# A change to a kernel

A Trainium2 kernel in raw Bass. Each change is traced through the code before it is run; then its result is given, and at the end why.

## The inputs

From the reference program:

~~~python
D_MODEL = 1024
BATCH = 1
SEQ = 512
DEPTH = 1
DEC_BATCH = 8
DEC_SEQ = 4
PAST_LEN = 4096
PAGE_SIZE = 128
ML_HEADS = 4
ML_DK = 128
ML_DV = 128
GLA_HEADS = 4
GLA_DK = 64
GLA_DV = 128
GLA_RANK = 16
GLA_TAU = 16.0
MIX_WIDTH = ML_HEADS * ML_DV + GLA_HEADS * GLA_DV
CHUNK = 64
N_MEM = 256
XA_HEADS = 4
XA_DH = D_MODEL // XA_HEADS
D_FF = 2816
EPS = 1e-6
IN_SIZES = (ML_HEADS * ML_DK, ML_HEADS * ML_DK, ML_HEADS * ML_DV, ML_HEADS, ML_HEADS, ML_HEADS * ML_DV,
            GLA_HEADS * GLA_DK, GLA_HEADS * GLA_DK, GLA_HEADS * GLA_DV, GLA_RANK, GLA_HEADS * GLA_DV)
D_IN = sum(IN_SIZES)
kernel_name = 'hymba_mlstm_gla_macaron_memxattn_step'
~~~

The reference program's inputs, by name, type and shape:

~~~text
x_prompt: float32 [1, 512, 1024]
x_sample: float32 [8, 4, 1024]
mem_prompt: float32 [1, 256, 1024]
cache_mem_k: float32 [1, 8, 256, 4, 256]
cache_mem_v: float32 [1, 8, 256, 4, 256]
state_mlstm_c: float32 [1, 8, 4, 128, 128]
state_mlstm_n: float32 [1, 8, 4, 128]
state_mlstm_m: float32 [1, 8, 4]
state_gla_s: float32 [1, 8, 4, 64, 128]
ffn1_norm_g: float32 [1, 1024]
ffn1_w_gate: float32 [1, 1024, 2816]
ffn1_w_up: float32 [1, 1024, 2816]
ffn1_w_down: float32 [1, 2816, 1024]
mix_norm_g: float32 [1, 1024]
w_in: float32 [1, 1024, 3608]
mlstm_b_i: float32 [1, 4]
mlstm_b_f: float32 [1, 4]
mlstm_out_g: float32 [1, 512]
gla_w_a2: float32 [1, 16, 256]
gla_b_a: float32 [1, 256]
gla_out_g: float32 [1, 512]
w_out: float32 [1, 1024, 1024]
xattn_norm_g: float32 [1, 1024]
mem_norm_g: float32 [1, 1024]
xattn_w_q: float32 [1, 1024, 1024]
xattn_w_k: float32 [1, 1024, 1024]
xattn_w_v: float32 [1, 1024, 1024]
xattn_w_o: float32 [1, 1024, 1024]
ffn2_norm_g: float32 [1, 1024]
ffn2_w_gate: float32 [1, 1024, 2816]
ffn2_w_up: float32 [1, 1024, 2816]
ffn2_w_down: float32 [1, 2816, 1024]
final_norm_g: float32 [1024]
~~~

## The kernel

This version passes the check below. Parts that the changes do not touch are left out, as marked.

~~~python
import concourse.bass as bass
from concourse import mybir
from contextlib import ExitStack
D = 1024
ND = D // 128
TP, B, TS = 512, 8, 4
NS = B * TS
T = TP + NS
HT = T // 2
FF = 2816
NF = FF // 128
H, DK, DV, GK = 4, 128, 128, 64
# ... lines 13 to 20 left out
COL_MQ, COL_MI, COL_MF, COL_MO, COL_GQ, COL_GA, COL_GG = 0, 1536, 1540, 1544, 2056, 3080, 3096
# ... lines 22 to 29 left out
HALF = UNIT // 2
F32, F32R = mybir.dt.float32, mybir.dt.float32r
ALU, ACT, AX = mybir.AluOpType, mybir.ActivationFunctionType, mybir.AxisListType
def build(nc, a, o):
    ctx = ExitStack()
    with ctx:
        sems = {}
        def sem(name):
            if name not in sems:
                sems[name] = ctx.enter_context(nc.semaphore(name))
            return sems[name]
# ... lines 41 to 56 left out
        AT_SLOTS = AT_W - 4 * 4 * HALF
        AT_RING = AT_SLOTS + 10 * 4 * HALF
        slots, p = at("slots", [128, 10, HALF], AT_SLOTS)
# ... lines 60 to 99 left out
        cols, p = at("cols", [128, NC, 3, H], p)
# ... lines 101 to 275 left out
        P1, P2, P3, P4, P5, P6, P7, W11, W12, W21, W22 = range(11)
        N_PLAIN = 4
        COMBO = {P1: 0, P2: 2, P3: 1, P4: 6, P5: 3, P6: 5, P7: 4}
        SLOT = {P1: 0, P6: 0, P3: 1, P2: 1, P4: 2, P7: 3, P5: 4, W11: 0, W12: 1, W22: 2, W21: 3}
        CHUNKS = ((0, 4), (8, 3), (14, 4))
        JOBS = []
        for n in range(2):
            for c, (k0, nq) in enumerate(CHUNKS):
                for t in range(nq):
                    if t or not c:
                        JOBS.append(("gate", n, c, t))
                    JOBS.append(("up", n, c, t))
                if c + 1 < len(CHUNKS):
                    JOBS.append(("gate", n, c + 1, 0))
                JOBS += [("down", n, c, m) for m in range(4)]
                if c + 1 < len(CHUNKS):
                    pass
        N_JOB = len(JOBS) // 2
        SEQ, GROUPS = [], []
        for n in range(2):
            base_ = len(SEQ)
            for J in range(N_JOB * n, N_JOB * n + N_PLAIN):
                SEQ += [(J, W11), (J, W21), (J, W12), (J, W22)]
            pairs = [(k, k + 1) for k in range(base_, base_ + 4 * N_PLAIN, 2)]
            for J in range(N_JOB * n + N_PLAIN, N_JOB * (n + 1)):
                k = len(SEQ)
                if J == N_JOB * n + N_PLAIN:
                    SEQ += [(J, P1)]
                elif JOBS[J][0] == "down" and JOBS[J - 1][0] == "up":
                    SEQ += [(J - 1, P3), (J, P1)]
                else:
                    SEQ += [(J, P1), (J - 1, P3)]
                pairs += [(k,)] if J == N_JOB * n + N_PLAIN else [(k, k + 1)]
                k = len(SEQ)
                SEQ += [(J, P6), (J, P5), (J, P7), (J, P2), (J, P4)]
                pairs += [(k, k + 1), (k + 2, k + 3), (k + 4,)]
            pairs += [(len(SEQ),)]
            SEQ += [(N_JOB * (n + 1) - 1, P3)]
            GROUPS += pairs
        N_PROD = len(SEQ) // 2
        AT = {jp: i for i, jp in enumerate(SEQ)}
        assert N_JOB % 2 == 0 and N_PROD == 7 * N_JOB - 3 * N_PLAIN
        RING_AT = (0, 0)
        CHAIN = [k for k in range(len(SEQ)) if SEQ[k][1] in (P1, P6, P7)]
        CHAIN_NO = {SEQ[k]: q for q, k in enumerate(CHAIN)}
        def plain(J):
            return J % N_JOB < N_PLAIN
        def nth(J):
            return J // N_JOB * (N_JOB - N_PLAIN) + J % N_JOB - N_PLAIN + 1
        N_NTH = N_JOB - N_PLAIN
        TILE_NO, SILU_NO, q = {}, {}, 0
        for J in range(2 * N_JOB):
            for m in range(2):
                if plain(J) and (JOBS[J][0], m) != ("up", 1):
                    TILE_NO[J, m] = len(TILE_NO) + 1
            if JOBS[J][0] == "gate":
                SILU_NO[J] = (q + 1, q + (1 if plain(J) else 2))
                q = SILU_NO[J][1]
        def gate_of_quad(J):
            return max(j for j in range(J + 1) if JOBS[j][0] == "gate" and JOBS[j][1:] == JOBS[J][1:])
        def half_size(J):
            return 128 * (CHUNKS[JOBS[J][2]][1] if JOBS[J][0] == "down" else 4)
        GROUPS = [g for pair_ in GROUPS for g in
                  ([pair_] if len({half_size(SEQ[k][0]) for k in pair_}) == 1 else [(k,) for k in pair_])]
        GROUP_OF = {k: g for g in range(len(GROUPS)) for k in GROUPS[g]}
        G_FIRST = [GROUP_OF[N_PROD * n] for n in range(2)] + [len(GROUPS)]
        def quad_of(J):
            return NF // 2 * JOBS[J][1] + CHUNKS[JOBS[J][2]][0] // 2 + JOBS[J][3]
        SUM_NO = {}
        for k in range(len(SEQ)):
            if SEQ[k][1] in (P1, P2):
                SUM_NO[SEQ[k][0], P6 if SEQ[k][1] == P1 else P3] = len(SUM_NO) + 1
# ... lines 348 to 353 left out
        def two(a_, b_):
            stop = b_ + 1 if b_ > a_ else b_ - 1
            return slice(a_, stop if stop >= 0 else None, b_ - a_)
        def sources(g):
            q = [slot_of(*SEQ[k]) for k in GROUPS[g]]
            hs = half_size(SEQ[GROUPS[g][0]][0])
            if len(q) == 1:
                return slots[:, q[0], 0:hs]
            return slots[:, two(q[0], q[1]), 0:hs]
        def ring_part(g, part):
            q = [ring_slot(k) for k in GROUPS[g]]
            hs = half_size(SEQ[GROUPS[g][0]][0])
# ... lines 366 to 370 left out
        def y_bank(J):
            return x_bank(J) + (2 if JOBS[J][0] == "down" else 1)
        def z_bank(J):
            return x_bank(J) + (1 if JOBS[J][0] == "down" else 2)
        def bank_of(J, p_):
            return x_bank(J) if p_ in (P1, P6, P7, P4) else y_bank(J) if p_ in (P5, P3) else z_bank(J)
        def part_of(J, p_):
            if p_ == P7:
                return part3[:, :]
            return parts[:, J % 2, (1 if p_ == P1 else 0) if JOBS[J][0] != "down" else (0 if p_ == P1 else 1), :]
        def adders_to(J):
            return sum(JOBS[j][0] != "gate" and not plain(j) for j in range(J + 1))
        def all_adders():
            return adders_to(2 * N_JOB - 1)
# ... lines 385 to 391 left out
        gate = [by_row(a["ffn1_w_gate"]), by_row(a["ffn2_w_gate"])]
        up = [by_row(a["ffn1_w_up"]), by_row(a["ffn2_w_up"])]
        down = [by_row(a["ffn1_w_down"]), by_row(a["ffn2_w_down"])]
        def last_up(n):
            return max(J for J in range(N_JOB * n, N_JOB * (n + 1)) if JOBS[J][0] == "up")
        LAST_UP = CHUNKS[-1][1] - 1
        mem_k_out = o["mem_k"][0, 0].rearrange("(mb p) h d -> p mb (h d)", p=128)
        mem_v_out = o["mem_v"][0, 0].rearrange("(mb p) h d -> p mb (h d)", p=128)
        block = ctx.enter_context(nc.Block())
        @block.sync
        def _(sp):
            raw_ready = [sem(f"raw_ready{n}") for n in range(4)]
            lo_done = sem("lo_done")
            sp.dma_start(const[:, 0:C_LEVEL], a["consts"][:, 0:C_LEVEL]).then_inc(sem("const_in"), 16)
            for c in range(NC):
                sp.dma_start(xp_nat[:, c, :], a["x_prompt"][0, c * L:(c + 1) * L, :]).then_inc(sem(f"x_in{c}"), 16)
            def load(slot, src, free):
                if free is not None:
                    sp.wait_ge(lo_done, free)
                kts, cols = src.shape[1], src.shape[2]
                dst = raw[slot][:, 0:kts * cols].rearrange("p (k c) -> p k c", k=kts)
                sp.dma_start(dst, src).then_inc(raw_ready[slot], 16)
            def load_job(J):
                kind, n, c, t = JOBS[J]
                k0, nq = CHUNKS[c]
                b_, nk = 5 * (J % 2), half_size(J) // 128
                if kind == "down":
                    src = [down[n][:, k0:k0 + 2 * nq, 128 * (2 * t + m):128 * (2 * t + m) + 128] for m in range(2)]
                else:
                    src = [(gate if kind == "gate" else up)[n][:, :, 128 * (k0 + t + nq * m):128 * (k0 + t + nq * m) + 128]
                           for m in range(2)]
                def block(q):
                    return slots[:, b_ + q, 0:128 * nk].rearrange("p (k c) -> p k c", c=128)
                if n and J % N_JOB < 2:
                    sp.wait_ge(lo_done, N_UNIT)
                if plain(J):
                    for q, (m, h), name in ((0, (0, 0), "main"), (3, (1, 0), "main"), (1, (0, 1), "job"), (2, (1, 1), "job")):
                        if J % N_JOB >= 2:
                            sp.wait_ge(sem("prod_lo"), below(J - 2, {0: W11, 3: W21, 1: W12, 2: W22}[q]))
                        sp.dma_start(block(q), src[m][:, h * nk:(h + 1) * nk, :]).then_inc(sem(f"{name}_in{J % 2}"), 16)
                    return
                if plain(J - 2):
                    sp.wait_ge(sem("prod_lo"), below(J - 2, W21))
                else:
                    sp.wait_ge(sem("prod_lo"), max(below(J - 2, P5), below(J - 2, P7)))
                for q in (3, 4):
                    sp.dma_start(block(q), src[1][:, 0:nk, :]).then_inc(sem(f"left_in{J % 2}"), 16)
                if plain(J - 2):
# ... lines 440 to 450 stand in the diff
            def load_blocks(w, u0, bodies, col, step=512):
                with sp.Fori(0, bodies) as i:
                    for k in range(4):
                        load((u0 + k) % 4, w[:, :, bass.ds(i * step + (col + 128 * k), 128)], i * 4 + (u0 + k - 3))
            def load_first(u, src):
                J = N_JOB - 1
                if u == 0:
                    sp.wait_ge(sem("prod_lo"), max(below(J, P5), below(J, P7)))
                if u == 1:
                    sp.wait_ge(sem("prod_lo"), below(J, P6))
                    sp.wait_ge(sem("slot_sums"), SUM_NO[J, P3])
                if u == 2:
                    sp.wait_ge(sem("prod_lo"), max(below(J, P3), below(J, P4)))
                if u == 3:
                    sp.wait_ge(sem("prod_mm"), N_PROD)
                if src is not None:
                    load(u, src, None)
            for J in range(N_JOB):
# ... lines 469 to 472 left out
            sp.dma_start(gate_unit[:, :, :], w_in[:, :, COL_MI:COL_MI + 128]).then_inc(sem("gate_i_in"), 16)
            sp.wait_ge(sem("gate_i_in"), 16)
            sp.dma_start(gate_unit[:, :, 32:32 + H], w_in[:, :, COL_MF:COL_MF + H])\
              .then_inc(raw_ready[(U_IN + 1) % 4], 16)
            for k in range(8):
                src = w_in[:, :, COL_GQ + 128 * k:COL_GQ + 128 * k + 128]
                if k < 2:
                    load_first(Z_GQ + k, src)
                else:
                    load((Z_GQ + k) % 4, src, Z_GQ + k - 3)
# ... lines 483 to 491 left out
            for J in range(N_JOB, 2 * N_JOB):
                load_job(J)
            for c in range(NC):
                sp.wait_ge(sem("y_act"), c + 1)
                sp.wait_ge(sem("y_dve"), c + 1)
                sp.dma_start(o["y_prompt"][0, c * L:(c + 1) * L, :], yf_tok[:, c, :]).then_inc(sem("y_out"), 16)
            sp.wait_ge(sem("y_act"), NC + 1)
            sp.wait_ge(sem("y_dve"), NC + 1)
            sp.dma_start(o["y_sample"].rearrange("b t d -> (b t) d"), yf_s[:, :]).then_inc(sem("y_out"), 16)
            sp.wait_ge(sem("y_out"), 16 * (NC + 1))
        @block.gpsimd
        def _(pool):
            steps = [0]
            def link(ins):
                steps[0] += 1
                ins.then_inc(sem("pool_chain"), 1)
                pool.wait_ge(sem("pool_chain"), steps[0])
            pool.wait_ge(sem("x_in3"), 16)
            pool.dma_start(const[:, C_LEVEL:], a["consts"][:, C_LEVEL:]).then_inc(sem("small_in"), 16)
            pool.dma_start(sel[:, :, :], a["sel"].rearrange("h (k p) -> h k p", k=H)).then_inc(sem("small_in"), 16)
            pool.dma_start(a2w[:, :], a["gla_w_a2"][0]).then_inc(sem("small_in"), 16)
            pool.dma_start(gate_b[0:H, :], a["mlstm_b_i"].rearrange("a h -> h a")).then_inc(sem("small_in"), 16)
# ... lines 514 to 534 stand in the diff
            pool.wait_ge(sem("norm_inv"), 2)
            pool.memset(lv_acc[:, :, :, :], 0.0).then_inc(sem("zeros_set"), 1)
            c_in = a["state_mlstm_c"][0].rearrange("b h k v -> h k b v")
            s_in = a["state_gla_s"][0].rearrange("b (p r) k v -> p (r k) b v", r=2)
            c_out = o["mlstm_c_s"][0].rearrange("b h k v -> h k b v")
            s_out = o["gla_s_s"][0].rearrange("b (p r) k v -> p (r k) b v", r=2)
            pool.wait_ge(sem("pe_unit"), U_IN + NZ)
            pool.wait_ge(sem("rows_made"), 1)
            for h in range(H):
                pool.dma_start(ring[:, h, :, :], c_in[h]).then_inc(sem("state_in"), 16)
            pool.wait_ge(sem("levels_done"), 1)
            pool.dma_start(s_nrow[:, :], a["state_mlstm_n"][0].rearrange("b h k -> (b h) k"))\
                .then_inc(sem("n_in"), 16)
            for pr in range(2):
                pool.dma_start(gla_ring[:, pr, :, :], s_in[pr]).then_inc(sem("gla_in"), 16)
            pool.memset(s_st[64:128, 0:H:2, :], 0.0).then_inc(sem("zeros_set"), 1)
# ... lines 551 to 589 left out
            def load_cache(src, b, buf):
                pool.dma_start(kv[buf][:, :, :], src[0, b].rearrange("(mb p) h d -> p mb (h d)", p=128))\
# ... lines 592 to 601 left out
            pool.wait_ge(sem("mem_kT_mm"), 2)
            pool.wait_ge(sem("k_stored"), 16)
            load_cache(a["cache_mem_k"], 3, K_BUF[3])
            for b in range(4, B):
                pool.wait_ge(sem("kT_mm"), 4 * (b - 3))
                load_cache(a["cache_mem_k"], b, K_BUF[b])
            pool.wait_ge(sem("kT_mm"), 4 * 5)
            load_cache(a["cache_mem_v"], 0, V_BUF[0])
            pool.wait_ge(sem("sc_mm"), NC)
            pool.wait_ge(sem("q_padded"), 1)
            for b in range(1, 4):
                load_cache(a["cache_mem_v"], b, V_BUF[b])
            for b in range(4, 7):
                pool.wait_ge(sem("kT_mm"), 4 * (b + 2))
                load_cache(a["cache_mem_v"], b, V_BUF[b])
# ... lines 617 to 624 stand in the diff
            pe_unit, evac = sem("pe_unit"), sem("evac")
            steps = [0]
            def link(ins):
                steps[0] += 1
                ins.then_inc(sem("act_chain"), 1)
                act.wait_ge(sem("act_chain"), steps[0])
            def split(u0, i=0, per=0):
                act.wait_ge(raw_ready[u0 % 4], 16 * (u0 // 4 + 1) + i * (4 * per))
                if u0 < 2:
                    act.wait_ge(sem("prod_mm"), 1 + max(k for k in range(N_PROD) if ring_slot(k) in ((1, 2), (3, 4))[u0]))
                else:
                    act.wait_ge(pe_unit, i * per + (u0 - 1))
                act.activation(w_hi[u0 % 2][:, :], raw[u0 % 4][:, :], ACT.Copy).then_inc(sem("hi_done"), 1)
            def square(r, src, ready, value, i=0, per=0):
                act.wait_ge(ready, value)
                if r >= 2:
                    act.wait_ge(sem("acc_done"), i * per + (r - 1))
                act.activation(sq[r % 2][:, :], src, ACT.Square).then_inc(sem("sq_done"), 1)
# ... lines 643 to 653 left out
                   .then_inc(sem("xnh_done"), 1)
            act.dma_start(xs_nat[:, :], a["x_sample"].rearrange("b t d -> (b t) d")).then_inc(sem("xs_in"), 16)
            rows_of = [("ffn1_norm_g", G_FFN1, 8), ("mix_norm_g", G_MIX, 8), ("xattn_norm_g", G_XA, 8),
                       ("ffn2_norm_g", G_FFN2, 8), ("final_norm_g", G_FIN, 8),
                       ("mem_norm_g", G_MEM, 8), ("mlstm_out_g", G_ML, 4), ("gla_out_g", G_GLA, 4), ("gla_b_a", G_BA, 2)]
            for name, g, n in rows_of:
                src = a[name] if name == "final_norm_g" else a[name][0]
                act.dma_start(gain_rows[g:g + n, :], src.rearrange("(n p) -> n p", p=128))\
                    .then_inc(sem("gains_in"), 16)
            act.preload_act_table_set(LOG_EXP)
            def x_square(c):
                n = L if c < NC else NS
                src = xp_nat[:, c, :] if c < NC else xs_nat[:, :]
                link(act.activation(x_junk[0:n, :], src, ACT.Square, accum_out=x_ss[0:n, c:c + 1]))
            def split_hi(g):
# ... lines 669 to 681 stand in the diff
                    act.wait_ge(sem("prod_mm"), last_ - 4)
                elif last_ >= N_PROD:
                    act.wait_ge(pe_unit, N_UNIT - (1 if last_ - N_PROD < 2 else 0))
                act.activation(ring_part(g, 0), sources(g), ACT.Copy).then_inc(sem("prod_hi"), 1)
            def xs_hi_of(n, j, part):
                lo, hi = ((0, 3), (3, 7))[part]
                act.wait_ge(sem("xf_made"), 16 * n + 4 * j + (1, 4)[part])
                act.activation(xs_hi[:, lo:hi, j, :], xf8[:, lo + 1:hi + 1, :], ACT.Copy).then_inc(sem("xs_hi_done"), 1)
            def plain_silu(J):
                act.wait_ge(sem("tile_read"), TILE_NO[J, 1])
                act.activation(gt[:, :, :], gt[:, :, :], ACT.Silu).then_inc(sem("silu_done"), 1)
            def product_done(k):
                J, p_ = SEQ[k]
                kind, n, c, t = JOBS[J]
                if p_ in (P1, P6, P7):
                    act.wait_ge(sem("prod_mm"), k + 1)
                    if nth(J) > 2 and p_ != P7:
                        act.wait_ge(sem("fs_read"), nth(J) - 2)
                    if nth(J) > 1 and p_ == P7:
                        act.wait_ge(sem("c22_read"), nth(J) - 1)
                    act.activation(part_of(J, p_), ps[:, x_bank(J), 0:HT], ACT.Copy, scale=-1.0 if p_ == P7 else 1.0)\
                       .then_inc(sem("part_made"), 1)
                if p_ == P4 and kind == "gate":
# ... lines 705 to 708 left out
            def gate_rest(J):
                act.wait_ge(sem("fs_read"), nth(J))
# ... lines 711 to 719 left out
            def tile_done(J, m):
                n, d = JOBS[J][1], 2 * JOBS[J][3] + m
                if n == 0:
                    norm_hi(G_MIX, d, sem("fs_read"), nth(J))
                    square(d, x[:, d, :], sem("fs_read"), nth(J))
                else:
                    square(24 + d, x[:, d, :], sem("fs_read"), nth(J))
            def kind_at(k, p_, kind):
                return 0 <= k < 2 * N_PROD and SEQ[k][1] == p_ and JOBS[SEQ[k][0]][0] == kind
            def ffn(n):
                first, end, after = N_PROD * n, N_PROD * (n + 1), N_PROD * n + 4 * N_PLAIN
                act.preload_act_table(ACT.Silu)
                for k in range(first, end + 4):
                    J = SEQ[k][0] if k < after else None
                    if first <= k < end and k >= after:
                        product_done(k)
                    if kind_at(k, P3, "up") and SEQ[k][0] == last_up(n):
                        h_hi(SEQ[k][0], 0)
                        h_hi(SEQ[k][0], 1)
                    if k + 5 < end:
# ... lines 740 to 742 left out
                    if k < after:
                        if (k - first) % 4 == 3 and JOBS[J][0] == "gate":
# ... lines 745 to 748 left out
                    if k - first in (8, 16):
                        h_hi(N_JOB * n + (k - first) // 4 - 1, 0)
                        h_hi(N_JOB * n + (k - first) // 4 - 1, 1)
                    if n == 0 and k == end - 1:
                        split(U_IN)
                    if after <= k - 5 < end and kind_at(k - 5, P3, "gate"):
                        gate_rest(SEQ[k - 5][0])
                    if after <= k - 3 < end and kind_at(k - 3, P3, "up") and SEQ[k - 3][0] != last_up(n):
                        h_hi(SEQ[k - 3][0], 0)
                    if after <= k - 5 < end and kind_at(k - 5, P3, "up") and SEQ[k - 5][0] != last_up(n):
                        h_hi(SEQ[k - 5][0], 1)
                    for m in range(2):
                        if first <= k - 1 - 2 * m < end - 1 and kind_at(k - 1 - 2 * m, P3, "down")\
# ... lines 762 to 784 left out
            J = N_JOB - 1
# ... lines 786 to 821 left out
            def kv_evac(n):
                act.wait_ge(pe_unit, U_KV + 4 * n + 4)
                dst, q = (mem_k_nat, mem_v_nat)[n // 2], 2 * (B_KV[n] % 4)
                cols = slice(512 * (n % 2), 512 * (n % 2) + 512)
                act.activation(dst[:, 0, cols], ps[:, q, :], ACT.Copy, scale=mem_r[:, 0, 0:1])
                act.activation(dst[:, 1, cols], ps[:, q + 1, :], ACT.Copy, scale=mem_r[:, 0, 1:2]).then_inc(evac, 1)
# ... lines 828 to 844 left out
            for k in range(NZ):
# ... lines 846 to 867 left out
                if k == S_ROWS:
                    act.wait_ge(sem("rows_made"), 1)
                    for dst, src, scale in ((R_WI, R_WI, 1.0), (R_EM, R_M, -1.0), (R_WL, R_WL, 1.0)):
                        act.activation(rows[:, dst, :], rows[:, src, :], ACT.Exp, scale=scale)\
# ... lines 872 to 880 left out
            def key_tokens(c):
# ... lines 882 to 884 left out
                for h in range(H):
                    ins = act.activation(kw_tok[:, h, :], ps[:, 4, h * DK:(h + 1) * DK], ACT.Copy,
                                         scale=cols[:, c, 1, h:h + 1])
# ... lines 888 to 1046 left out
        @block.vector
        def _(dve):
# ... lines 1049 to 1058 left out
            def add_square(r):
# ... lines 1060 to 1063 left out
                else:
                    dve.wait_ge(sem("acc_done"), r)
                    dve.tensor_tensor(acc[:, :], acc[:, :], sq[r % 2][:, :], ALU.add).then_inc(sem("acc_done"), 1)
# ... lines 1067 to 1072 left out
            link(dve.memset(acc[:, TP:T], 0.0))
            for c in range(NC):
                if c == 3:
                    dve.wait_ge(sem("gain_mm"), 1)
                    dve.tensor_copy(gains[:, :], ps[:, 0, 256:256 + N_GAIN])
                    dve.tensor_copy(x[:, :, TP:T], ps[:, 0, 0:ND * NS].rearrange("p (d t) -> p d t", d=ND))\
                       .then_inc(sem("xs_made"), 1)
                dve.wait_ge(sem("xT_mm"), c + 1)
                dve.tensor_copy(x[:, 4:8, c * L:(c + 1) * L], ps[:, 2 * c + 1, :].rearrange("p (d t) -> p d t", d=4))\
                   .then_inc(sem("x_dve"), 1)
            def split_lo(g):
                dve.wait_ge(sem("prod_hi"), g + 1)
                dve.tensor_tensor(ring_part(g, 1), sources(g), ring_part(g, 0).bitcast(F32), ALU.subtract)\
                   .then_inc(sem("prod_lo"), 1)
                for k in GROUPS[g]:
                    J, p_ = SEQ[k]
# ... lines 1089 to 1095 stand in the diff
                        dve.wait_ge(sem("prod_lo"), g + 1)
# ... lines 1097 to 1102 stand in the diff
                dve.wait_ge(sem("xs_hi_done"), 8 * n + 2 * j + part + 1)
                dve.tensor_tensor(xs_lo[:, lo:hi, j, :], xf8[:, lo + 1:hi + 1, :], xs_hi[:, lo:hi, j, :].bitcast(F32),
                                  ALU.subtract).then_inc(sem("xs_lo_done"), 1)
            def negative_sum(buf, out, a_, b_):
                return dve.scalar_tensor_tensor(out=buf[:, out], in0=buf[:, a_], scalar=-1.0, in1=buf[:, b_],
                                                op0=ALU.mult, op1=ALU.subtract)
            def xf_of(n, gain, j):
                if j or n:
                    dve.wait_ge(sem("xs_lo_done"), 8 * n + 2 * j)
                dve.scalar_tensor_tensor(out=xf8[:, 1::-1, :], in0=halves(x[:, j, :]),
                                         scalar=gains[:, gain + j:gain + j + 1], in1=rhalf, op0=ALU.mult, op1=ALU.mult)
                dve.scalar_tensor_tensor(out=xf8[:, 3:1:-1, :], in0=halves(x[:, j + 4, :]),
                                         scalar=gains[:, gain + j + 4:gain + j + 5], in1=rhalf, op0=ALU.mult, op1=ALU.mult)\
                   .then_inc(sem("xf_made"), 1)
            def xf_sums(n, j):
                dve.wait_ge(sem("xf_made"), 16 * n + 4 * j + 1)
# ... lines 1119 to 1126 left out
            def plain_out(J, m):
                b_ = x_bank(J) + 2 * m
                dve.wait_ge(sem("prod_mm"), AT[J, (W12, W22)[m]] + 1)
                if JOBS[J][0] == "gate":
                    dve.tensor_tensor(two_of(gt, m), ps[:, b_:b_ + 2, 0:HT], rhalf, ALU.mult).then_inc(sem("tile_read"), 1)
                else:
                    dve.tensor_tensor(two_of(hf8, m), ps[:, b_:b_ + 2, 0:HT], two_of(gt, m), ALU.mult)\
# ... lines 1134 to 1138 left out
            def evac_left(J):
                dve.wait_ge(sem("part_made"), CHAIN_NO[J, P6] + 1)
                xt = x_pair(JOBS[J][3])[:, 0:2, :]
                link(dve.scalar_tensor_tensor(out=xt, in0=parts[:, J % 2, :, :], scalar=0.5, in1=xt,
                                              op0=ALU.mult, op1=ALU.add))
            def evac_c22(J):
                kind = JOBS[J][0]
                Y = ps[:, y_bank(J), 0:HT]
                dve.wait_ge(sem("part_made"), CHAIN_NO[J, P7] + 1)
                dve.wait_ge(sem("prod_mm"), AT[J, P5] + 1)
                if kind == "down":
                    xt = x_pair(JOBS[J][3])[:, 3, :]
                    link(dve.tensor_tensor(part3[:, :], part3[:, :], Y, ALU.subtract))
                    ins = dve.scalar_tensor_tensor(out=xt, in0=part3[:, :], scalar=0.5, in1=xt, op0=ALU.mult, op1=ALU.add)
                else:
                    ins = dve.tensor_tensor((gt if kind == "gate" else hf8)[:, 2, :], part3[:, :], Y, ALU.subtract)
                ins.then_inc(sem("c22_read"), 1)
            def evac_x(J, k):
                kind, X = JOBS[J][0], ps[:, x_bank(J), 0:HT]
                if kind == "gate":
                    return
                dve.wait_ge(sem("prod_mm"), k + 1)
                if kind == "down":
                    xt = x_pair(JOBS[J][3])[:, 2, :]
                    dve.scalar_tensor_tensor(out=xt, in0=X, scalar=-0.5, in1=xt, op0=ALU.mult, op1=ALU.add)\
# ... lines 1164 to 1168 left out
            def evac_fs(J, k):
                kind, q = JOBS[J][0], x_bank(J) + 1
                FS = ps[:, q:q + 2, 0:HT]
                dve.wait_ge(sem("prod_mm"), k + 1)
                if kind == "down":
                    xt = x_pair(JOBS[J][3])[:, 0:2, :]
                    dve.scalar_tensor_tensor(out=xt, in0=FS, scalar=0.5, in1=xt, op0=ALU.mult, op1=ALU.add)\
                       .then_inc(sem("fs_read"), 1)
                else:
                    dve.wait_ge(sem("part_made"), CHAIN_NO[J, P6] + 1)
                    dve.tensor_tensor((gt if kind == "gate" else hf8)[:, 0:2, :], FS, parts[:, J % 2, :, :], ALU.add)\
                       .then_inc(sem("fs_read"), 1)
            def h_of(J):
                dve.wait_ge(sem("fs_read"), nth(J))
# ... lines 1183 to 1199 left out
            def final_gain(q, d, lo, hi):
                dve.tensor_scalar(yf[:, d, lo:hi], x[:, d, lo:hi], gains[:, G_FIN + d:G_FIN + d + 1], None, ALU.mult)\
                   .then_inc(sem("yf_done"), q)
            def tile_done(J, m):
                n, d = JOBS[J][1], 2 * JOBS[J][3] + m
                dve.wait_ge(sem("fs_read"), nth(J))
                if n == 0:
                    norm_lo(1, G_MIX, d)
                    add_square(d)
                else:
                    final_gain(1, d, 0, T)
                    add_square(24 + d)
            def kind_at(k, p_, kind):
                return 0 <= k < 2 * N_PROD and SEQ[k][1] == p_ and JOBS[SEQ[k][0]][0] == kind
            def ffn(n):
# ... lines 1215 to 1220 stand in the diff
                            split_lo(g)
                    if k < after:
                        J, q = SEQ[k][0], (k - first) % 4
                        if q >= 2:
                            plain_out(J, q - 2)
                        if q == 3 and JOBS[J][0] == "up":
                            h_sums(J)
                        if q == 0 and JOBS[J][0] == "up":
                            plain_scale(J - 1)
                        j, step_ = divmod(k - first - 1, 3)
                        if k > first and j < 4:
                            if step_ == 0:
                                xf_of(n, gain, j)
                            if step_ == 1:
                                xf_sums(n, j)
# ... lines 1236 to 1238 left out
                    if k - first in (9, 17):
                        h_lo(N_JOB * n + (k - first) // 4 - 1, 0)
                    if k - first in (10, 18):
                        h_lo(N_JOB * n + (k - first) // 4 - 1, 1)
                    if after <= k - 1 < end:
                        J, p_ = SEQ[k - 1]
                        if p_ == P6 and JOBS[J][0] == "down":
                            evac_left(J)
                        if p_ == P7:
                            evac_c22(J)
                    if after <= k < end:
                        J, p_ = SEQ[k]
                        if p_ == P4:
                            evac_x(J, k)
                        if p_ == P3:
                            evac_fs(J, k)
                            if JOBS[J][0] == "up" and J == last_up(n):
                                h_of(J)
                                h_sums(J)
                                h_lo(J, 0)
                                h_lo(J, 1)
                    if n == 0 and k == end:
                        split(U_IN)
                    if after <= k - 1 < end and kind_at(k - 1, P3, "up") and SEQ[k - 1][0] != last_up(n):
                        h_of(SEQ[k - 1][0])
                    if after <= k - 2 < end and kind_at(k - 2, P3, "up") and SEQ[k - 2][0] != last_up(n):
                        h_sums(SEQ[k - 2][0])
                    if after <= k - 4 < end and kind_at(k - 4, P3, "up") and SEQ[k - 4][0] != last_up(n):
                        h_lo(SEQ[k - 4][0], 0)
                    if after <= k - 6 < end and kind_at(k - 6, P3, "up") and SEQ[k - 6][0] != last_up(n):
                        h_lo(SEQ[k - 6][0], 1)
                    for m in range(2):
                        if after <= k - 1 - 2 * m < end - 1 and kind_at(k - 1 - 2 * m, P3, "down")\
                           and JOBS[SEQ[k - 1 - 2 * m][0]][1:3] == (n, 2):
                            tile_done(SEQ[k - 1 - 2 * m][0], m)
            split_lo(0)
            for d in range(5):
                norm_lo(0, G_FFN1, d)
            split_lo(1)
# ... lines 1278 to 1293 left out
            def add_block(d, buf, scale):
                dve.scalar_tensor_tensor(out=halves(x[:, d, :].rearrange("p a t -> p (a t)")), in0=pair(buf),
                                         scalar=scale, in1=halves(x[:, d, :].rearrange("p a t -> p (a t)")),
                                         op0=ALU.mult, op1=ALU.add).then_inc(evac, 1)
# ... lines 1298 to 1331 left out
            def make_decay():
# ... lines 1333 to 1335 left out
                for n in range(2):
                    ins = dve.tensor_tensor_scan(decay[:, n, :], restart, lv_e[:, n, :], 0.0, ALU.mult, ALU.add)
                link(ins)
            def level_diff(n):
# ... lines 1340 to 1342 left out
                if half <= 16:
                    dst = lv_e[:, :, :].rearrange("p f t -> p (f t)").rearrange("p (b t) -> p b t", t=2 * half)
                    src = decay[:, :, :].rearrange("p f t -> p (f t)").rearrange("p (b t) -> p b t", t=2 * half)
                    dve.tensor_tensor(dst, src, src[:, :, half - 1:half].broadcast_to(list(src.shape)),
                                      ALU.subtract).then_inc(sem("lv_diff"), 1)
                else:
                    dst = lv_e[:, :, 0:TP].rearrange("p f (b t) -> p f b t", t=2 * half)
                    src = decay[:, :, 0:TP].rearrange("p f (b t) -> p f b t", t=2 * half)
                    dve.tensor_tensor(dst, src, src[:, :, :, half - 1:half].broadcast_to(list(src.shape)),
# ... lines 1352 to 1375 left out
            def level_sum():
# ... lines 1377 to 1390 left out
                link(dve.tensor_tensor(s_a, s_ta[:, 0, :], s_ta[:, 1, :], ALU.add))
                link(dve.tensor_tensor(s_a, s_a, s_ta[:, 2, :], ALU.add))
# ... lines 1393 to 1395 left out
            def into_chunk():
# ... lines 1397 to 1401 left out
                for n in range(2):
                    src = decay[:, n, 0:TP].rearrange("p (c t) -> p c t", c=NC)
                    dve.tensor_tensor(lv_e[:, n, 0:TP].rearrange("p (c t) -> p c t", c=NC),
                                      src[:, :, L - 1:L].broadcast_to([128, NC, L]), src, ALU.subtract)
                    src = decay[:, n, TP:T].rearrange("p (b t) -> p b t", b=B)
                    ins = dve.tensor_tensor(lv_e[:, n, TP:T].rearrange("p (b t) -> p b t", b=B),
                                            src[:, :, TS - 1:TS].broadcast_to([128, B, TS]), src, ALU.subtract)
# ... lines 1409 to 1417 left out
            def make_rows():
# ... lines 1419 to 1421 left out
                dve.tensor_tensor_scan(early(E_B), restart[0:H, :], early(E_W), 0.0, ALU.mult, ALU.add)
                dve.tensor_tensor_scan(early(E_M, 0, TP), early(E_W, 0, TP), early(E_U, 0, TP), 0.0, ALU.add, ALU.max)
# ... lines 1424 to 1427 left out
                link(dve.tensor_tensor_scan(scan_in[:, 2, :, :].rearrange("p b t -> p (b t)"),
                                            scan_in[:, 0, :, :].rearrange("p b t -> p (b t)"),
                                            scan_in[:, 1, :, :].rearrange("p b t -> p (b t)"), 0.0, ALU.add, ALU.max))
                link(dve.tensor_copy(early_seq(E_M), scan_in[:, 2, :, 1:]))
            def make_weight_rows():
# ... lines 1433 to 1440 left out
                dve.tensor_tensor(row(R_WI), row(R_WI), row(R_W), ALU.add)
                dve.tensor_tensor(by_chunk(R_WL), by_chunk(R_U), by_chunk(R_W)[:, :, L - 1:L].broadcast_to([H, NC, L]),
                                  ALU.add)
                dve.tensor_tensor(by_seq(R_WL), by_seq(R_U), by_seq(R_W)[:, :, TS - 1:TS].broadcast_to([H, B, TS]),
                                  ALU.add).then_inc(sem("rows_made"), 1)
# ... lines 1446 to 1450 left out
            for k in range(NZ):
# ... lines 1452 to 1456 left out
                if k == S_DECAY:
# ... lines 1458 to 1460 left out
                    for n in range(2):
                        ins = dve.tensor_scalar(halves(decay[:, n, :]), ps[:, 4 + 2 * n:6 + 2 * n, 0:HT],
                                                gains[:, G_BA + n:G_BA + n + 1], None, ALU.add)
                    ins.then_inc(sem("y_decay"), 1)
                    link(dve.tensor_reduce(of_head[:, :], ident.rearrange("p (h t) -> p h t", h=H), AX.X, ALU.add))
                    dve.tensor_tensor(of_half[:, :], of_head[:, 0:2], of_head[:, 2:4], ALU.add)
# ... lines 1467 to 1478 left out
                if k == S_LOG:
                    dve.tensor_scalar(early(E_U), z[0:H, Z_GATE, :], gate_b[0:H, 0:1], None, ALU.add)
                    dve.tensor_scalar(early(E_W), z[32:32 + H, Z_GATE, :], gate_b[32:32 + H, 0:1], None, ALU.add)\
# ... lines 1482 to 1489 left out
                if k == S_ROWS + 1:
                    dve.wait_ge(sem("cols_mm"), 1)
                    dve.tensor_copy(cols[:, :, 0, :], ps[:, 6, 0:12 * NC].rearrange("p (c r h) -> p c r h", c=NC, r=3)[:, :, 0, :])
                    dve.tensor_scalar(cols[:, :, 1, :], ps[:, 6, 0:12 * NC].rearrange("p (c r h) -> p c r h", c=NC, r=3)
                                      [:, :, 1, :], DK ** -0.5, None, ALU.mult)
                    dve.tensor_copy(cols[:, :, 2, :], ps[:, 6, 0:12 * NC].rearrange("p (c r h) -> p c r h", c=NC, r=3)[:, :, 2, :])
                    dve.tensor_copy(il[:, :, :], ps[:, 6, 64:64 + H * NC].rearrange("p (h c) -> p h c", h=H))\
                       .then_inc(sem("cols_made"), 1)
                    for mask in (causal, s_causal):
                        link(dve.tensor_scalar(mask, mask, -1.0, 1.0e30, ALU.add, ALU.mult))
# ... lines 1500 to 1505 left out
            def chunk_weights(c):
# ... lines 1507 to 1509 left out
                for h in range(H):
                    ins = dve.scalar_tensor_tensor(out=ew[:, h, :], in0=ps[:, 6, h * L:(h + 1) * L],
                                                   scalar=cols[:, c, 0, h:h + 1], in1=causal, op0=ALU.add, op1=ALU.min)
# ... lines 1513 to 1522 left out
            def chunk_dens(c):
# ... lines 1524 to 1530 left out
                link(dve.scalar_tensor_tensor(out=r2, in0=dn, scalar=-1.0,
                                              in1=cols[:, c, 2, :].rearrange("p (b h) -> p b h", b=2),
# ... lines 1533 to 1536 left out
            def state_mlstm(c):
                dve.wait_ge(sem("cn_mm"), c + 1)
                if c:
                    dve.wait_ge(sem("cn_done"), c)
                    for h in range(H):
                        ins = dve.scalar_tensor_tensor(out=cn_st[:, h, :], in0=cn_st[:, h, :], scalar=il[:, h, c:c + 1],
                                                       in1=sums(3)[:, h // 2, h % 2, :], op0=ALU.mult, op1=ALU.add)
# ... lines 1544 to 1546 left out
            def state_gla(c):
# ... lines 1548 to 1550 left out
                for h in range(H):
                    r = 64 * (h % 2)
                    new = ps[r:r + 64, 5, h * DV:(h + 1) * DV]
                    if c:
                        ins = dve.scalar_tensor_tensor(out=s_st[r:r + 64, h, :], in0=s_st[r:r + 64, h, :],
                                                       scalar=e_last[r:r + 64, h // 2, c:c + 1], in1=new,
                                                       op0=ALU.mult, op1=ALU.add)
# ... lines 1558 to 1589 left out
            def sample_stats():
# ... lines 1591 to 1595 left out
                dve.scalar_tensor_tensor(out=ew_s, in0=ps[:, 7, 0:NS], scalar=scol[:, 0:1], in1=s_causal, op0=ALU.add,
# ... lines 1597 to 1617 left out
            def own_values(n):
                src = (v_s[:, 0:DV], gv_s)[n]
                dve.tensor_tensor(v_own[n][:, :, :], src.unsqueeze(1).broadcast_to([128, B, DV]),
# ... lines 1621 to 1662 left out
            dve.tensor_tensor(s_n2[:, :, :].rearrange("p b h -> p h b"),
                              ps[:, 6, 0:H * B].rearrange("p (h b) -> p h b", h=H),
                              s_n2[:, :, :].rearrange("p b h -> p h b"), ALU.add).then_inc(sem("n_new"), 1)
# ... lines 1666 to 1675 left out
            def state_update(n):
# ... lines 1677 to 1692 left out
                dve.tensor_tensor(st, ps[:, q:q + 2, :], st, ALU.add).then_inc(evac, 1)
# ... lines 1694 to 1814 left out
            dve.tensor_tensor(acc[:, :], acc[:, :], sq[0][:, :], ALU.add).then_inc(sem("acc_done"), 1)
            for c in range(NC + 1):
                second_half(c)
        @block.tensor
        def _(pe):
# ... lines 1820 to 1855 left out
            def unit(u, buf, hi, lo, k0, nk, first, last, only=None, made=None, base_=0, half_=None):
                for j in (range(nk) if only is None else (only,)):
                    wh = w_hi[u % 2][:, 128 * j:128 * j + 128]
                    wl = w_lo[u % 2][:, 128 * j:128 * j + 128]
                    for n, (w, m) in enumerate(((wh, hi), (wl, hi), (wh, lo))):
                        if made is not None and n in (0, 2):
                            pe.wait_ge(made[n // 2], base_ + j + 1)
                        for half in (range(2) if half_ is None else (half_,)):
                            ins = mm(ps[:, 2 * (buf % 4) + half, 0:HT], w, m[:, k0 + j, half * HT:(half + 1) * HT],
                                     first and j == 0 and n == 0, last and j == nk - 1 and n == 2)
                if (only is None or only == nk - 1) and half_ != 0:
# ... lines 1867 to 1869 left out
            def first_two(u0, b0, hi, lo, made, base_, g):
                pe.wait_ge(lo_done, u0 + 1)
                pe.wait_ge(sem("x_read"), adders_to(N_JOB - 2))
# ... lines 1873 to 1892 left out
            def plain_product(i):
                J, p_ = SEQ[i]
                n, m, kh = JOBS[J][1], int(p_ in (W21, W22)), int(p_ in (W12, W22))
                pe.wait_ge(sem("prod_lo"), GROUP_OF[i] + 1)
                if kh == 0 and J % N_JOB >= 2:
# ... lines 1898 to 1906 left out
                if kh == 0 and n == 1 and J % N_JOB < 2:
                    pe.wait_ge(evac, B_N4 - 2 + 2 * (J % 2) + m)
                wh, wl = ring_w[:, ring_slot(i), 0, :], ring_w[:, ring_slot(i), 1, :]
                for j in range(4):
                    cols_, d = slice(128 * j, 128 * j + 128), 4 * kh + j
                    for q, (w, xe) in enumerate(((wh, xe_hi), (wl, xe_hi), (wh, xe_lo))):
                        if J % N_JOB == 0 and q != 1:
# ... lines 1914 to 1918 left out
            def product(i):
                J, p_ = SEQ[i]
                kind, n, c, t = JOBS[J]
                nk = half_size(J) // 128
                pe.wait_ge(sem("prod_lo"), GROUP_OF[i] + 1)
                if plain(J - 2):
                    if p_ == P1:
# ... lines 1926 to 1929 left out
                else:
                    if p_ == P1:
                        if JOBS[J - 2][0] == "gate":
# ... lines 1933 to 1935 left out
                    if p_ in (P5, P2):
                        pe.wait_ge(sem("fs_read"), nth(J) - 2)
                if p_ == P6:
                    pe.wait_ge(sem("part_made"), CHAIN_NO[J, P1] + 1)
                if p_ == P7:
                    pe.wait_ge(sem("part_made"), CHAIN_NO[J, P6] + 1)
                if p_ == P4:
                    pe.wait_ge(sem("part_made"), CHAIN_NO[J, P7] + 1)
                if p_ == P3:
                    pe.wait_ge(sem("c22_read"), nth(J))
                dst, m = ps[:, bank_of(J, p_), 0:HT], COMBO[p_]
                wh, wl = ring_w[:, ring_slot(i), 0, :], ring_w[:, ring_slot(i), 1, :]
                start = p_ in (P1, P5, P2)
                for j in range(nk):
                    if kind == "down":
                        if j == nk - 1:
                            h_ready(NF // 2 * n + (CHUNKS[c][0] // 2 + CHUNKS[c][1] - 1), m)
                        hi, lo = hs[:, j, 0, m, :], hs[:, j, 1, m, :]
                    else:
                        if J % N_JOB == N_PLAIN:
# ... lines 1956 to 1960 left out
                    ins = mm(dst, wh[:, cols_], lo, False, j == nk - 1, not start)
# ... lines 1962 to 2220 left out
            for u in range(16):
# ... lines 2222 to 2225 left out
                for kt in range(2):
                    k = 2 * (u % 4) + kt
                    cols = slice(512 * kt, 512 * kt + 512)
                    for mb in range(2):
                        dst, toks = ps[:, 2 * (buf % 4) + mb, :], slice(128 * mb, 128 * mb + 128)
                        mm(dst, mem_hi[:, k, toks], w_hi[u % 2][:, cols], k == 0, False)
                        mm(dst, mem_hi[:, k, toks], w_lo[u % 2][:, cols], False, False)
                        ins = mm(dst, mem_lo[:, k, toks], w_hi[u % 2][:, cols], False, k == 7)
# ... lines 2234 to 2359 left out
            for i in range(N_PROD, 2 * N_PROD):
# ... lines 2361 to 2365 left out
                if SEQ[i] in ((2 * N_JOB - 1, P2), (2 * N_JOB - 1, P4)):
# ... lines 2367 to 2419 left out
def kernel(**inputs):
# ... lines 2421 to 2428 left out
    for name, value in given.items():
        arrays[f"in_{name}"] = value
        a[name] = nc.dram_tensor(f"in_{name}", value.shape, _mybir.dt.from_np(value.dtype), kind="ExternalInput").ap()
    for name, shape in _OUTS:
        o[name] = nc.dram_tensor(f"out_{name}", shape, _mybir.dt.float32, kind="ExternalOutput").ap()
# ... lines 2434 to 2436 left out
~~~

## The check

Each version is built for the chip and then run in the instruction-level simulator with its race detector on. The run must end, and the outputs must be finite and agree with the reference within bounds. A version can fail by a data race, a semaphore race, a deadlock, NaN or inf, wrong values, a read of memory that it has not written, or a refusal by the build. The simulator fills memory that was never written with NaN and refuses most reads of bytes that still belong to an earlier tile.

## Change 1, to the kernel above

~~~diff
--- before.py
+++ after.py
@@ -440,11 +440,11 @@
                     sp.wait_ge(sem("prod_lo"), below(J - 2, W22))
                 else:
                     sp.wait_ge(sem("prod_lo"), max(below(J - 2, P4), below(J - 2, P5)))
-                sp.dma_start(block(2), src[1][:, nk:2 * nk, :]).then_inc(sem(f"main_in{J % 2}"), 16)
+                sp.dma_start(block(2), src[1][:, nk:2 * nk, :]).then_inc(sem(f"left_in{J % 2}"), 16)
                 if not plain(J - 2):
                     sp.wait_ge(sem("prod_lo"), below(J - 2, P6))
                     sp.wait_ge(sem("slot_sums"), SUM_NO[J - 2, P3])
-                sp.dma_start(block(0), src[0][:, 0:nk, :]).then_inc(sem(f"main_in{J % 2}"), 16)
+                sp.dma_start(block(0), src[0][:, 0:nk, :]).then_inc(sem(f"left_in{J % 2}"), 16)
                 if not plain(J - 2):
                     sp.wait_ge(sem("prod_lo"), below(J - 2, P3))
                 sp.dma_start(block(1), src[0][:, nk:2 * nk, :]).then_inc(sem(f"job_in{J % 2}"), 16)
@@ -514,21 +514,6 @@
             pool.dma_start(gate_b[32:32 + H, :], a["mlstm_b_f"].rearrange("a h -> h a")).then_inc(sem("small_in"), 16)
             pool.dma_start(m0[:, :], a["state_mlstm_m"][0].rearrange("b h -> h b"),
                            allow_slow_non_contiguous=True).then_inc(sem("small_in"), 16)
-            def add_on_load(J):
-                kind, n, c, t = JOBS[J]
-                k0, nq = CHUNKS[c]
-                b_, nk = 5 * (J % 2), half_size(J) // 128
-                if kind == "down":
-                    cols = [down[n][:, k0:k0 + 2 * nq, 128 * (2 * t + m):128 * (2 * t + m) + 128] for m in range(2)]
-                else:
-                    cols = [(gate if kind == "gate" else up)[n][:, :, 128 * (k0 + t + nq * m):128 * (k0 + t + nq * m) + 128]
-                            for m in range(2)]
-                pool.wait_ge(sem(f"left_in{J % 2}"), 32 * ((nth(J) + 1) // 2))
-                for q, src in ((4, cols[1][:, nk:2 * nk, :]), (3, cols[0][:, 0:nk, :])):
-                    pool.dma_start(slots[:, b_ + q, 0:128 * nk].rearrange("p (k c) -> p k c", c=128), src,
-                                   accum_op=ALU.add).then_inc(sem(f"sum_in{J % 2}"), 16)
-            for J in range(N_PLAIN, N_JOB):
-                add_on_load(J)
             pool.wait_ge(sem("evac"), B_IN)
             pool.memset(gla_a[64:128, :, :, 0:64], 0.0).then_inc(sem("zeros_set"), 1)
             pool.wait_ge(sem("zeros_set"), 1)
@@ -617,8 +602,6 @@
             pool.wait_ge(sem("av_mm"), NC)
             pool.wait_ge(sem("v_stored"), 16)
             load_cache(a["cache_mem_v"], 7, V_BUF[7])
-            for J in range(N_JOB + N_PLAIN, 2 * N_JOB):
-                add_on_load(J)
         @block.scalar
         def _(act):
             raw_ready = [sem(f"raw_ready{n}") for n in range(4)]
@@ -669,13 +652,15 @@
                 last_ = GROUPS[g][-1]
                 for k in GROUPS[g]:
                     J, p_ = SEQ[k]
-                    if p_ in (P1, P4, W11, W21):
-                        act.wait_ge(sem(f"main_in{J % 2}"), 32 * (J // 2 + 1))
+                    if p_ in (W11, W21):
+                        act.wait_ge(sem(f"main_in{J % 2}"), 32 * (J % N_JOB // 2 + 1 + N_PLAIN // 2 * (J // N_JOB)))
+                    elif p_ in (P1, P4):
+                        act.wait_ge(sem(f"left_in{J % 2}"), 64 * ((nth(J) + 1) // 2))
                     elif p_ in (P2, W12, W22):
                         act.wait_ge(sem(f"job_in{J % 2}"), 16 * (J // 2 + 1 + N_PLAIN // 2 * (J // N_JOB)
                                                                  + min(J % N_JOB // 2 + 1, N_PLAIN // 2)))
                     elif p_ in (P5, P7):
-                        act.wait_ge(sem(f"sum_in{J % 2}"), 32 * ((nth(J) + 1) // 2))
+                        act.wait_ge(sem("s13_made"), nth(J))
                     else:
                         act.wait_ge(sem("slot_sums"), SUM_NO[J, p_])
                 if last_ % N_PROD >= 5:
@@ -1089,7 +1074,7 @@
                     b_, hs = 5 * (J % 2), half_size(J)
                     if p_ == P1:
                         dve.wait_ge(sem("prod_lo"), g + 1)
-                        dve.wait_ge(sem(f"sum_in{J % 2}"), 32 * ((nth(J) + 1) // 2))
+                        dve.wait_ge(sem("s13_made"), nth(J))
                         dve.tensor_tensor(slots[:, b_, 0:hs], slots[:, b_, 0:hs], slots[:, b_ + 4, 0:hs], ALU.add)\
                            .then_inc(sem("slot_sums"), 1)
                     if p_ == P2:
@@ -1097,6 +1082,11 @@
                         dve.wait_ge(sem("slot_sums"), SUM_NO[J, P6])
                         dve.tensor_tensor(slots[:, b_ + 1, 0:hs], slots[:, b_ + 1, 0:hs], slots[:, b_, 0:hs], ALU.add)\
                            .then_inc(sem("slot_sums"), 1)
+            def add_left(J):
+                b_, hs_ = 5 * (J % 2), half_size(J)
+                dve.wait_ge(sem(f"left_in{J % 2}"), 64 * ((nth(J) + 1) // 2))
+                dve.tensor_tensor(slots[:, b_ + 3:b_ + 5, 0:hs_], slots[:, b_ + 3:b_ + 5, 0:hs_],
+                                  slots[:, b_:b_ + 3:2, 0:hs_], ALU.add).then_inc(sem("s13_made"), 1)
             rhalf = rinv[:, :].rearrange("p (h t) -> p h t", h=2)
             def xs_lo_of(n, j, part):
                 lo, hi = ((0, 3), (3, 7))[part]
@@ -1215,6 +1205,10 @@
                 first, end, after = N_PROD * n, N_PROD * (n + 1), N_PROD * n + 4 * N_PLAIN
                 gain = (G_FFN1, G_FFN2)[n]
                 for k in range(first, end + 4):
+                    if k == after - 4:
+                        add_left(N_JOB * n + N_PLAIN)
+                    if after <= k < end and SEQ[k][1] == P5 and SEQ[k][0] + 1 < N_JOB * (n + 1):
+                        add_left(SEQ[k][0] + 1)
                     if k + 4 < end and k > first:
                         g = GROUP_OF[k + 4]
                         if GROUPS[g][-1] == k + 4:
~~~

### Trace

1. The hunks in order.
   - `load_job`: blocks 2 and 0 of a non-plain job now increment `left_in` instead of `main_in`.
   - Pool: `add_on_load` and both its loops go, and with them every `sum_in` increment.
   - ACT `split_hi`: W11/W21 keep `main_in` with a new formula. P1/P4 wait for `left_in` at 64 per job, and P5/P7 for `s13_made`.
   - DVE `split_lo`: the P1 sum waits for `s13_made`.
   - DVE `add_left`: new, adds slots b, b+2 into b+3, b+4.
   - DVE `ffn`: two call sites for it.

2. Job counts. Chunk 0 gives 8 gate/up jobs, one early gate and 4 downs. Chunk 1 gives 5, 1 and 4. Chunk 2 gives 7 and 4. So N_JOB = 34, with 4 plain and 30 others per FFN. `nth` runs 1..30 for J = 4..33 and 31..60 for J = 38..67. N_JOB is even, so odd `nth` goes with even J.

3. `left_in`. Each non-plain job makes four increments of 16 (blocks 3, 4, 2, 0), 64 in all.
   - J=4 waits 64*((1+1)//2) = 64, J=5 waits 64 on the other parity, and J=6 waits 128.
   - J=33 (nth 30) waits 960, after 15 odd jobs. J=38 (nth 31) waits 64*16 = 1024, and J=67 waits 1920.
   - Each equals the total issued through that job.

4. `main_in`. Only plain jobs increment it now, two DMAs each (blocks 0 and 3). J=0 waits 32*(0+1+0) = 32 and J=2 waits 64. J=34 waits 32*(0+1+2) = 96 and J=36 waits 128. Odd jobs match. `job_in` still gets 32 per plain job and 16 per other job, with its formula untouched.

5. Is the sum the same? The removed code accumulated `cols[1][:, nk:2 * nk, :]` into slot 4 and `cols[0][:, 0:nk, :]` into slot 3. `slots[:, b_:b_ + 3:2, 0:hs_]` picks b and b+2. Block 0 holds `src[0][:, 0:nk, :]` and block 2 holds `src[1][:, nk:2 * nk, :]`. So b+3 gains block 0 and b+4 gains block 2: the same operands. For b=5 the slice gives 5 and 7, within 10 slots. A down job of chunk 1 has hs = 384, the width that the DMAs fill.

6. Operand legality. Both inputs are SBUF tensors over all partitions, so they start in the same quadrant, which is the case the Trainium skill's VectorE page asks for. The output is exactly in0. Stepped slot slices are already used by `sources`.

7. Could slot 0 be altered before `add_left` reads it? The P1 sum writes `slots[:, b_, 0:hs]` on the same engine, after `dve.wait_ge(sem("s13_made"), nth(J))`. That page warns that DVE program order alone does not make a read-after-write safe. This wait covers both the read of b and the result in b+4. ACT reads slots 3 and 4 for P7/P5 only after `s13_made`. DVE's `split_lo` of those groups follows `prod_hi`, hence `s13_made` as well.

8. Are all four DMAs landed before the add? `add_left` waits for the full 64 of its job. The DMA page warns that in-flight DMAs sharing one semaphore can fill each other's counts. Could J+2 lend counts to J? Blocks 3 and 4 of J+2 issue only after `max(below(J - 2, P5), below(J - 2, P7))`, taken for J+2. Those `prod_lo` values follow P5's `s13_made`, which follows the full `left_in` of J. So no increment of J+2 precedes the last one of J.

9. One wait differs: ACT's P4 wait on `left_in` can run after J+2's blocks 3 and 4 have begun to count, because SP waits only for P5 and P7. Can it pass wrongly? ACT has already waited for the same value at P1 of J, and the later increments are all ordered after the ones that reach it. The same increments therefore meet it on every schedule.

10. Write-after-read on reuse.
    - Block 2 of J+2 waits for P4 and P5 of J, both after `add_left(J)`.
    - Block 0 waits for P6 and `SUM_NO[J - 2, P3]`; the latter ends the P2 sum, the last reader of slot 0.
    - Blocks 3 and 4 wait for P5 and P7. The P1 sum's read of slot 4 precedes J's P5 group in `split_lo`, since the P2 sum and P6 split also wait on `slot_sums`.
    - With a plain predecessor, W21 covers slots 0 and 3 (W11 is in its group) and W22 covers slot 2.

11. Deadlock, first trip: `add_left(4)` at k = first+12. Job 4's loads need W21 and W22 of job 2, at positions 8 to 11. `split_lo` has covered positions through 15 by the end of iteration 11. P1 of job 4 is position 16, split in iteration 12 after `add_left`. Its P6/P5 pair is 17 and 18, split at k = 14. The order holds.

12. Next trip: job 4 holds 16..21, so P5 is 18 and calls `add_left(5)`. Job 5's loads need plain job 3, long split. P1 of job 5 is at 22 or 23, split at k = 18 or 19, after the call.

13. Middle trip: with job J at s..s+6, P5 is s+3. By then positions through s+6 are split. `load_job(J+1)` needs P5, P7, P4, P6 and the P2 sum of J-1, all done earlier on DVE. SP must first finish block 1 of J, which needs P3 of J-2, also done. P1 of J+1 is s+7 or s+8, so its sum comes no earlier than iteration s+3, where the call stands first. ACT's wait for P5 of J+1 comes later, with `if k+5 < end` in view; its exact split line is left out.

14. Last trip: P5 of J=33 fails `SEQ[k][0] + 1 < N_JOB * (n + 1)`, so 30 calls are made per FFN. `s13_made` reaches 30 and then 60, matching `nth`. For n=1, J=38 is called at k = after-4 as 31.

15. Removed Pool work. The next Pool step waits for `evac` at `B_IN`, then memsets `gla_a`; the printed wait is independent of the removed DMAs. The second loop was the last on Pool. No printed wait on `sum_in` remains, and the left-out lines cannot be checked for one. `load_first` waits for P5, P7, P6 and the sums of J=33, which follow the last `add_left`.

16. Weighing. Counts, operands, slot reuse and engine order all close. The riskiest new access is `add_left` reading slots b and b+2 just after their DMAs. It is closed by `dve.wait_ge(sem(f"left_in{J % 2}"), 64 * ((nth(J) + 1) // 2))` together with the `s13_made` wait before the P1 sum. The remaining doubt is the redundant P4 wait of step 9 and the unseen lines. The forecast is that the version should pass.

Verdict before the run: it passes the check (chance of passing: 86 in 100).

### Result

The version passed the check. It also gave the right result on a Trainium2 chip.

## Why change 1 passed

A near version deadlocked:

~~~text
DeadlockException: Deadlock detected!
simulate(): machine quiescent with 18 timeline(s) still parked — deadlock:
  core 0 I-1109: parked on SemWait { wait: SyncWait { sync_type: semaphore, id: 124, ant_name: Some("evac"), wait_mode: sem_ge_imm, wait_value: Some(2), wait_reg: None }, receive_overhead_ns: 35 }
  core 0 I-1722: parked on SemWait { wait: SyncWait { sync_type: semaphore, id: 117, ant_name: Some("slot_sums"), wait_mode: sem_ge_imm, wait_value: Some(31), wait_reg: None }, receive_overhead_ns: 4 }
[cut]
~~~

From that version to this one:

~~~diff
--- before.py
+++ after.py
@@ -1206,4 +1206,8 @@
                 gain = (G_FFN1, G_FFN2)[n]
                 for k in range(first, end + 4):
+                    if k == after - 4:
+                        add_left(N_JOB * n + N_PLAIN)
+                    if after <= k < end and SEQ[k][1] == P5 and SEQ[k][0] + 1 < N_JOB * (n + 1):
+                        add_left(SEQ[k][0] + 1)
                     if k + 4 < end and k > first:
                         g = GROUP_OF[k + 4]
@@ -1248,8 +1252,4 @@
                                 h_lo(J, 0)
                                 h_lo(J, 1)
-                    if k == after - 5:
-                        add_left(N_JOB * n + N_PLAIN)
-                    if after <= k < end and SEQ[k][1] == P5 and SEQ[k][0] + 1 < N_JOB * (n + 1):
-                        add_left(SEQ[k][0] + 1)
                     if n == 0 and k == end:
                         split(U_IN)
~~~

The tightest place is where `add_left(SEQ[k][0] + 1)` stands in DVE's `ffn` loop. `split_lo` for P1 of a job waits for `s13_made` at `nth(J)`, and only `add_left` on that same DVE queue raises it. `add_left` must therefore be issued first.

Usually P1 and the previous job's P3 form one group, split one iteration after the P5 of the job before. `GROUPS` is broken into single products where `half_size` differs. JOBS[18] is a gate (512) and JOBS[19] the first chunk-1 down (384). With P5 of job 18 at position s, P1 of job 19 is s+4 and a group of its own, so `if GROUPS[g][-1] == k + 4:` fires at k = s, the very iteration that calls `add_left(19)`.

The near version called `add_left` after `split_lo`, so DVE would wait for `s13_made` 16 ahead of its own increment. Its message fits: `slot_sums` 31 is 2*15+1, the P1 sum of the 16th non-plain job, J=19, and ACT needs it for P6. DVE's own wait is cut from the message, but the printed code makes it the root: nothing else raises `s13_made`, and the only lines that differ move these calls. The `evac` wait would follow from it. The new place, ahead of `if k + 4 < end and k > first:`, keeps the order. The rule comes from the code: an engine cannot pass its own wait.

The trace in hindsight. The forecast was right. Step 13 decided it: the sum comes "no earlier than iteration s+3, where the call stands first", which is exactly the order that the near version lacked. It did not say that the second call meets this limit only where unequal half sizes leave P1 in a group of its own, at jobs 18/19 and 22/23 of each FFN; the first call meets it at job 4, as step 11 found. Steps 13 and 15 leaned on left-out lines (ACT's split call, a possible `sum_in` wait), and step 12 left P1 of job 5 at "22 or 23"; it is 22. The simulator pass settles step 9's doubt about the P4 wait and step 15's about unseen waits for that run; the separate chip run gave the right result.

To carry over. When an engine's increment moves into the same queue as a wait on it, check which call comes first in the tightest iteration, including where unequal sizes split a pair and bring the wait one iteration forward.
